# A change to a kernel

A Trainium2 kernel in raw Bass. Each change is traced through the code before it is run; then its result is given, and at the end why.

## The inputs

From the reference program:

~~~python
D_MODEL = 1024
BATCH = 1
SEQ = 128
DEPTH = 2
DEC_BATCH = 1
DEC_SEQ = 256
PAST_LEN = 128
GRID_W = 64
N_MIXERS = 2
N_MLSTM_LAYERS = (DEPTH + 1) // 2
N_ATTN_LAYERS = DEPTH // 2
EPS = 1e-6
M_HEADS = 4
M_DQK = D_MODEL // (2 * M_HEADS)
M_DV = D_MODEL // M_HEADS
M_CHUNK = 128
M_CONV_W = 3
M_QK_DIM = 2 * M_HEADS * M_DQK
M_V_DIM = M_HEADS * M_DV
M_IN_DIM = M_QK_DIM + M_V_DIM + M_V_DIM + 4 * M_HEADS
M_F_BIAS_LO = 3.0
M_F_BIAS_HI = 6.0
A_HEADS = 16
A_KV_HEADS = 4
A_HEAD_DIM = D_MODEL // A_HEADS
A_ROPE_AXIS = A_HEAD_DIM // 2
ROPE_THETA = 10000.0
Q_BLOCK = 128
A_QKV_DIM = (A_HEADS + 2 * A_KV_HEADS) * A_HEAD_DIM
P_HEADS = 8
P_NKEYS = 128
P_NEXPERTS = P_NKEYS * P_NKEYS
P_DKEY = 256
P_TOPK = 16
P_TOKEN_BLOCK = 128
kernel_name = 'hybrid_mlstm_gqa_peer_diffusion_step'
~~~

The reference program's inputs, by name, type and shape:

~~~text
x_prompt: float32 [1, 128, 1024]
x_sample: float32 [1, 256, 1024]
state_mlstm_C: float32 [1, 1, 2, 4, 128, 256]
state_mlstm_n: float32 [1, 1, 2, 4, 128]
state_mlstm_m: float32 [1, 1, 2, 4]
cache_attn_k: float32 [1, 1, 4, 128, 64]
cache_attn_v: float32 [1, 1, 4, 128, 64]
c: float32 [1, 1024]
c_ctx: float32 [1024]
ada_w: float32 [2, 1024, 6144]
ada_b: float32 [2, 6144]
norm_g: float32 [2, 2, 1024]
final_g: float32 [1024]
mlstm_w_in: float32 [1, 1024, 3088]
mlstm_conv_w: float32 [1, 3, 1024]
mlstm_conv_b: float32 [1, 1024]
mlstm_gate_b: float32 [1, 16]
mlstm_head_g: float32 [1, 1024]
mlstm_w_out: float32 [1, 1024, 1024]
attn_w_qkv: float32 [1, 1024, 1536]
attn_q_g: float32 [1, 64]
attn_k_g: float32 [1, 64]
attn_w_out: float32 [1, 1024, 1024]
peer_w_q: float32 [2, 1024, 2048]
peer_subkeys: float32 [2, 8, 2, 128, 128]
peer_u: float32 [2, 16384, 1024]
peer_v: float32 [2, 16384, 1024]
~~~

## The kernel

This version passes the check below. Parts that the changes do not touch are left out, as marked.

~~~python
import concourse.bass as bass
from concourse import mybir
from contextlib import ExitStack
import numpy as np
F32 = mybir.dt.float32
U32 = mybir.dt.uint32
ALU = mybir.AluOpType
ACT = mybir.ActivationFunctionType
AX = mybir.AxisListType
P = 128
D = 1024
KC = D // P
EPS = 1e-6
DEPTH = 2
MH, DQK, DV = 4, 128, 256
KSCALE = DQK ** -0.5
AH, AKV, HD = 16, 4, 64
ASCALE = HD ** -0.5
QKV = (AH + 2 * AKV) * HD
PH, NKEYS, TOPK = 8, 128, 16
NSETS = 2 * PH
EXPERTS = NKEYS * NKEYS
SLOTS = PH * TOPK
GS = 2
GROUPS = SLOTS // GS
QUARTERS = 4
QH = PH // QUARTERS
RING = 6
WC = 256
WRING = 3
BANKS = 6
NEG = -1.0e30
SIDE_PLACES = [(0, 1, 3, 4, 5), (1, 3, 5), (1, 3, 5), (0, 1, 3, 4, 5), (1, 3, 5), (1, 3, 5)]
BLOCKS = {"P": [0], "S": [1, 2]}
COND = [0, 1, 1]
SMALL, _at = {}, 0
for _name, _n in [("ident", P), ("ones", P), ("tri", 2 * P), ("mask", 2 * P), ("iota", TOPK), ("pick", 2),
                  ("cos", 2 * 32), ("sin", 2 * 32), ("cond", 2 * KC), ("ada_b", DEPTH * 48),
                  ("norm_g", DEPTH * 2 * KC), ("final_g", KC), ("head_g", KC), ("conv_w", 3 * KC),
                  ("conv_b", KC), ("gate_b", 16), ("q_g", HD), ("k_g", HD), ("m0", 8), ("w_gate", KC * 16)]:
    SMALL[_name] = (_at, _n)
    _at += _n
NSMALL = _at
def plan():
    def norm(l, w, g):
        for b in BLOCKS[g]:
            yield ("NORM", l, w, b)
            yield ("NT", l, w, b)
    def mlstm(g):
# ... lines 50 to 67 left out
    def attention(g):
        nb = len(BLOCKS[g])
        yield from norm(1, 0, g)
        yield from (("AQKV", g, h) for h in range(3))
        if g == "S":
            yield ("AC", g)
        yield from (("AN", g, b) for b in range(nb))
        yield from (("AT", g, b) for b in range(nb))
        yield from (("AS", g, b, kv) for b in range(nb) for kv in range(AKV))
        yield ("T2", 1, g)
        yield from (("OUT", 1, g, h) for h in range(2))
    def choice(l, g, b, quarters, queries):
        for q in quarters:
            if queries:
                yield ("PQ", l, g, q)
            yield from ((k, l, g, b, q) for k in ("PS", "PT", "PC", "PG"))
    def cost(s):
        both = "S" in s
        return {"MLQK": 13, "MLV": 13, "MLO": 13, "OUT": 13, "PQ": 13, "AQKV": 13, "AS": 11, "MOD": 10}.get(s[0], 0) / (2 - both) \
            or {"MLA": 8, "MLG": 8, "MLN": 10, "PS": 4, "PC": 5, "PG": 7, "PT": 5, "AN": 15, "CONV": 6, "NT": 4}.get(s[0], 6)
# ... lines 88 to 103 left out
    def between(steps, extra):
        for s in steps:
            if s in extra:
                yield extra[s]
            yield s
# ... lines 109 to 131 left out
PLAN = list(plan())
FIRST_SCORES = ("PS", 0, "P", 0, 0)
# ... lines 134 to 186 left out
MOD_ROWS, MOD_COLUMNS = (0, 1, 3, 5), (2, 4, 6, 7)
def weight_tiles(s, A):
    k = s[0]
    def cols(w, first, n, per):
        return [(w[first + j], per * (j + 1) - 1) for j in range(n)]
    if k == "MOD":
# ... lines 193 to 209 left out
def weight_loads(A):
    loads, turns, free_at, tiles = [], {}, {}, 0
    last_early = PLAN.index(("PS", 0, "P", 0, QUARTERS - 1))
    for i, s in enumerate(PLAN):
        for src, last in weight_tiles(s, A):
            n = len(loads)
            place = n % (WRING + RING * GS) if i <= last_early else n % WRING
            turns[place] = turns.get(place, 0) + 1
            loads.append((src, place, turns[place], free_at.get(place, 0)))
            free_at[place] = tiles + last + 1
        tiles += len(psum_tiles(s))
    return loads, free_at
ACT_ENDS = ("INIT", "CONV")
IDLE = {"P": ("INIT", "NORM", "CONV", "MLN", "PT", "PC", "PG", "AN", "FIN", "YOUT"), "A": ("PT", "PC", "OUT", "FIN"),
        "D": ("INIT", "MLQK", "PQ", "AQKV", "T2", "AC", "GATE", "FG")}
def dve_ends(s):
    return s[0] in ("MLV", "MLG", "MLB", "MLN", "MLO", "OUT", "PT", "PC", "PG", "AN", "FIN", "YOUT", "NORM") \
        or (s[0] == "MOD" and s[2] in (1, 4))
def needed(i, who):
    s = PLAN[i]
    def after(*kinds):
        return max(j for j in range(i) if PLAN[j][0] in kinds) + 1
# ... lines 232 to 246 left out
def has_side(order, ring):
    return ring in SIDE_PLACES[order]
def side_sums(n):
    return sum(has_side(g // GROUPS, g % RING) for g in range(n))
def trunk(nc, A, O):
    ctx = ExitStack()
    with ctx:
        def sb(name, shape, dt=F32):
            return ctx.enter_context(nc.sbuf_tensor(name, shape, dt))
        def sem(name):
            return ctx.enter_context(nc.semaphore(name))
# ... lines 258 to 262 left out
        small = sb("small", [P, NSMALL])
        diag = sb("diag", [P, RING * GS, P])
        eidx = sb("eidx", [P, 3, SLOTS], U32)
        gate = sb("gate", [P, 3, SLOTS])
        act_in = sb("act_in", [P, RING, GS])
        act_out = sb("act_out", [P, RING, GS])
        wv = sb("wv", [P, RING, GS])
        cs = sb("cs", [P, KC, 32])
        side = sb("side", [P, D])
        modT = sb("modT", [P, DEPTH, 48, 2])
        gain = sb("gain", [P, DEPTH, 2, KC, 2])
        mod_rows = sb("mod_rows", [P, 2, WC])
        st = sb("st", [P, 256])
        ARENA = 8220
        arena = sb("arena", [P, ARENA])
        def cst(name):
            a, n = SMALL[name]
            return small[:, a:a + n]
        ident, ones = cst("ident"), cst("ones")
        tri = cst("tri").rearrange("p (d n) -> p d n", d=2)
        mask = cst("mask").rearrange("p (d n) -> p d n", d=2)
        norm_g = cst("norm_g").rearrange("p (l w k) -> p l w k", l=DEPTH, w=2)
        ada_b = cst("ada_b").rearrange("p (l n) -> p l n", l=DEPTH)
        conv_w = cst("conv_w").rearrange("p (f j) -> p f j", j=3)
        w_gate = cst("w_gate").rearrange("p (k n) -> p k n", k=KC)
        def area(at, *shape):
            n = 1
            for v in shape:
                n *= v
            assert at + n <= ARENA, (at, shape)
            a = arena[:, at:at + n]
            if len(shape) == 2:
                a = a.rearrange("p (a b) -> p a b", b=shape[1])
            if len(shape) == 3:
                a = a.rearrange("p (a b c) -> p a b c", b=shape[1], c=shape[2])
            return a, at + n
        xn, at = area(0, D)
        raw, _ = area(at, KC, 2 * P + 2)
        hm, _ = area(at, 2, D)
        at += KC * (2 * P + 2)
        cv, at = area(at, KC, 2 * P)
        va, at = area(at, 2, MH, DV + 1)
        Cst, at = area(at, MH, DV + 1)
        W = xn[:, 0:512].rearrange("p (h n) -> p h n", n=P)
        WT = xn[:, 512:1024].rearrange("p (h n) -> p h n", n=P)
# ... lines 308 to 311 left out
        def normed(s):
            return xb[:, 1, :] if s[1:3] == (0, 0) and s[3] > 0 else xn
        qkv, at = area(D, 2, QKV)
        qTa, at = area(at, AH // 2, 2 * P)
        kTa, at = area(at, AKV, 3 * P)
        kdup, at = area(at, AKV, 2, HD)
# ... lines 318 to 321 left out
        qTp, at = area(D, NSETS, 2 * P)
        sc, at = area(at, NSETS, NKEYS)
        cand, at = area(at, PH // 2, TOPK * TOPK)
        top1 = Nflat[:, 0:256].rearrange("p (s k) -> p s k", k=TOPK)
        i1f = Nflat[:, 256:512].rearrange("p (s k) -> p s k", k=TOPK)
        topc = Nflat[:, 512:640].rearrange("p (s k) -> p s k", k=TOPK)
        pij = Nflat[:, 640:896].rearrange("p (a s) -> p a s", a=2)
        i1u = xn[:, 0:256].bitcast(U32).rearrange("p (s k) -> p s k", k=TOPK)
        posu = xn[:, 256:384].bitcast(U32).rearrange("p (s k) -> p s k", k=TOPK)
        piju = xn[:, 384:640].bitcast(U32).rearrange("p (a s) -> p a s", a=2)
        e12 = xn[:, 640:896].rearrange("p (a s) -> p a s", a=2)
        def cols(a, n):
            return st[:, a:a + n]
        ssq, ms, sd, rstd = (cols(i * 20, 20) for i in range(4))
        ig = cols(80, 16).rearrange("p (b d h) -> p b d h", b=2, d=2)
        nlf = cols(96, 16).rearrange("p (b d h) -> p b d h", b=2, d=2)
        bt = cols(112, 32).rearrange("p (b n) -> p b n", b=2)
        rcol = cols(144, 16).rearrange("p (b d h) -> p b d h", b=2, d=2)
        mst = cols(160, 8).rearrange("p (d h) -> p d h", d=2)
        rall, rmx, nMp = cols(168, 4), cols(172, 4), cols(176, 4)
        t12, ae = cols(180, 8), cols(188, 8)
        dww, dw = cols(196, 8), cols(204, 8)
        den, rden = cols(212, 4), cols(216, 4)
        mpp = cols(220, 4)
        smx, nsmx, rsum, rrs = cols(224, 4), cols(228, 4), cols(232, 4), cols(236, 4)
        gsum, grec = cols(240, 8), cols(248, 8)
        gtmp = xn[:, 0:128].rearrange("p (a n) -> p a n", a=4)
        gates_all = gtmp[:, 0].rearrange("p (b n) -> p b n", b=2)
        acc = ctx.enter_context(nc.psum_tensor("acc", [P, D], F32))
        banks = [ctx.enter_context(nc.psum_tensor(f"bank{i}", [P, 512], F32)) for i in range(BANKS)]
        inputs_in = sem("inputs_in")
        w_in = [sem(f"weights_in{i}") for i in range(WRING + RING * GS)]
        loads, last_use = weight_loads(A)
        rows_in = [sem(f"rows_in{i}") for i in range(RING * GS)]
        tile_full = sem("tile_full")
        act_freed, dve_freed = sem("act_emptied_tile"), sem("dve_emptied_tile")
        freed = {"A": act_freed, "D": dve_freed}
        act_step, dve_step = sem("act_step"), sem("dve_step")
        act_chain, dve_chain = sem("act_chain"), sem("dve_chain")
# ... lines 361 to 366 left out
        tops, top_exp, experts_chosen = sem("tops"), sem("top_exp"), sem("experts_chosen")
# ... lines 368 to 382 left out
            def begin(i):
                place["first"] = before[i][0]
                s = PLAN[i]
                if s[0] in (*IDLE[who], "GROUPS") or (s[0] == "PS" and who == "A" and s[4]):
                    return 0, 0, 0, 0, 0
                counts = before[needed(i, who)]
                return (0, counts[1], 0, 0, 0) if s[0] == "PS" and who == "P" else counts
            def tile(j):
                return banks[(place["first"] + j) % BANKS]
            def full(j):
                return place["first"] + j + 1
            def by(j):
                return freed[owner[place["first"] + j][0]]
            def emptied(j):
                return owner[place["first"] + j][1]
            def next_of(sem, k=1):
                key = id(sem)
                seen[key] = seen.get(key, 0) + k
                return seen[key]
            def one():
                place["chain"] += 1
                return 1
            def noted():
                return place["chain"]
            return begin, tile, full, by, emptied, next_of, one, noted
        def weight_place(i):
            return wt[:, i, :] if i < WRING else rows[:, i - WRING, :]
        def tok(b):
            return slice(b * P, (b + 1) * P)
        GORDER = [(0, 0), (0, 1), (0, 2), (1, 0), (1, 1), (1, 2)]
# ... lines 413 to 416 left out
            def straight(g0, g1):
                for g in range(g0, g1):
                    n = base + g
                    body(order, n, g * GS, n % RING, n // RING, g)
# ... lines 421 to 436 left out
        def _(sp):
            sp.dma_start(small[:], A["small"]).then_inc(inputs_in, 16)
            sp.dma_start(x[:, 0, :], A["x_prompt"][0]).then_inc(inputs_in, 16)
            sp.dma_start(x[:, 1:3, :], A["x_sample"][0].rearrange("(b p) n -> p b n", p=P)).then_inc(inputs_in, 16)
            for src, place, turn, free in loads:
                if free:
                    sp.wait_ge(tile_full, free)
                sp.dma_start(weight_place(place)[:, 0:src.shape[1]], src).then_inc(w_in[place], 16)
        @block.gpsimd
        def _(pool):
            for n, (l, b) in enumerate(GORDER):
                for g in range(n * GROUPS, (n + 1) * GROUPS):
                    if g % (GROUPS // QUARTERS) == 0:
                        pool.wait_ge(experts_chosen, g // (GROUPS // QUARTERS) + 1)
                    if g >= RING:
                        pool.wait_ge(summed, g - RING + 1)
# ... lines 453 to 465 left out
            begin, tile, full, by, emptied, next_of, one, noted = places("P")
            used = [0]
            def open_tile(j):
                if full(j) > BANKS:
                    pe.wait_ge(by(j - BANKS), emptied(j - BANKS))
                return tile(j)
            def mm(out, lhsT, rhs, start, stop):
                return nc.tensor.matmul(out, lhsT, rhs, start=start, stop=stop)
            def weights():
                _, place, turn, _ = loads[used[0]]
                used[0] += 1
                pe.wait_ge(w_in[place], 16 * turn)
                return weight_place(place).rearrange("p (k n) -> p k n", k=KC)
            def product(out, lhs, rhs):
                for k in range(KC):
                    last = mm(out, lhs(k), rhs(k), k == 0, k == KC - 1)
                return last
            def transposes(out, ins):
                for i, a in enumerate(ins):
                    last = nc.tensor.transpose(out[:, i * P:(i + 1) * P], a, ident)
                return last
            def by_token(n_tiles, blocks):
                for j in range(n_tiles):
                    w = weights()
                    for b in range(blocks):
                        t = open_tile(j * blocks + b)
                        product(t[:, 0:WC], lambda k: hT[:, k, tok(b)], lambda k: w[:, k, :]).then_inc(tile_full, 1)
            def by_feature(n_tokens):
                for j in range(2):
                    w = weights()
                    for i in range(2):
                        t = open_tile(2 * j + i)
                        product(t[:, 0:n_tokens], lambda k: w[:, k, i * P:(i + 1) * P],
                                lambda k: hT[:, k, 0:n_tokens]).then_inc(tile_full, 1)
            def on_all_partitions(j, column):
                for i in range(2):
                    t = open_tile(j + i)
                    for k in range(4):
                        last = mm(t[:, k * P:(k + 1) * P], column(4 * i + k).to_broadcast([P, P]), ident, True, True)
                    last.then_inc(tile_full, 1)
            def add_up(order, n, ring, first):
                pe.wait_ge(diags, n + 1)
                for j in range(GS - has_side(order, ring)):
                    r = ring * GS + j
                    for h in range(2):
                        last = nc.tensor.matmul(acc[:, h * 512:(h + 1) * 512], diag[:, r, :],
                                                rows[:, r, D + h * 512:D + (h + 1) * 512],
                                                start=first and j == 0, stop=True, skip_group_check=True)
                last.then_inc(summed, 1)
            def group(order, n, slot, ring, turn, g):
                if g == 2 and n >= GROUPS:
                    pe.wait_ge(sum_read, n // GROUPS)
                if g is None or g >= 2:
                    add_up(order, n - 2, (ring - 2) % RING, g == 2)
            def last_groups(order, n):
                add_up(order, n - 2, (n - 2) % RING, False)
                add_up(order, n - 1, (n - 1) % RING, False)
# ... lines 523 to 648 left out
                    def values(i):
                        pe.wait_ge(by(4 + i), emptied(4 + i))
                        for c in range(nk):
                            v = vc[:, kv, :] if nk == 3 and c == 0 else \
                                qkv[:, c - (nk == 3), (AH + AKV + kv) * HD:(AH + AKV + kv + 1) * HD]
                            last = mm(out[:, i * HD:(i + 1) * HD], pTa[i % 2][:, c * P:(c + 1) * P], v,
                                      c == 0, c == nk - 1)
                        return last
# ... lines 657 to 670 left out
        def _(act):
            begin, tile, full, by, emptied, next_of, one, noted = places("A")
            sent = {"stored": 0, "state_out": 0}
            def f(out, in_, func, **kw):
                return nc.scalar.activation(out, in_, func, **kw)
            def copy_tile(j, out, n=512, view=None):
                act.wait_ge(tile_full, full(j))
                t = tile(j)[:, 0:n]
                f(out, view(t) if view else t, ACT.Copy).then_inc(act_freed, 1)
            def rsqrt_parts(src, out=xn):
                f(out, src, ACT.Square, accum_out=ssq[:, 0:1]).then_inc(squares, 1)
                act.wait_ge(mean_sq, next_of(mean_sq))
                f(sd[:, 0:1], ms[:, 0:1], ACT.Sqrt).then_inc(root, 1)
            def diagonals(order, n, ring):
                act.wait_ge(weighted, n + 1)
                for j in range(GS - has_side(order, ring)):
                    last = f(diag[:, ring * GS + j, :], ident, ACT.Copy, scale=wv[:, ring, j:j + 1])
                last.then_inc(diags, 1)
            def group(order, n, slot, ring, turn, g):
                act.wait_ge(dots, n + 1)
                f(act_out[:, ring, :], act_in[:, ring, :], ACT.Gelu).then_inc(gelus, 1)
                if g != 0:
                    diagonals(order, n - 1, (ring - 1) % RING)
            def last_groups(order, n):
                diagonals(order, n - 1, (n - 1) % RING)
            def store(out, in_):
                act.dma_start(out, in_).then_inc(stored, 16)
                sent["stored"] += 1
            act.wait_ge(inputs_in, 48)
            for n_entry in in_order("A"):
# ... lines 701 to 757 left out
                elif k == "MLG":
                    n = 8 * len(BLOCKS[s[1]])
                    act.wait_ge(abs_gate, next_of(abs_gate))
                    f(gtmp[:, 2, 0:n], gtmp[:, 1, 0:n], ACT.Exp, scale=-1.0).then_inc(act_chain, one())
                    act.wait_ge(act_chain, noted())
                    f(gtmp[:, 3, 0:n], gtmp[:, 2, 0:n], ACT.Ln, bias=1.0).then_inc(soft_gate, 1)
                elif k == "MLA":
                    _, g, d, b = s
# ... lines 766 to 770 left out
                    act.wait_ge(maxima, next_of(maxima))
                    f(ae, t12, ACT.Exp).then_inc(act_chain, one())
                    for h in range(MH):
                        last = f(W[:, h, :], W[:, h, :], ACT.Exp, bias=nMp[:, h:h + 1])
# ... lines 775 to 783 left out
                elif k == "MLC":
                    _, g, d, b = s
                    act.wait_ge(carry_in, next_of(carry_in))
                    f(dw, dww, ACT.Exp).then_inc(carry_exp, 1)
                    if g == "P":
                        act.wait_ge(by(MH), emptied(MH))
# ... lines 790 to 819 left out
                elif k == "PQ":
                    _, l, g, q = s
                    n = P * len(BLOCKS[g])
                    for i in range(4):
                        copy_tile(i, qTp[:, 4 * q + i, 0:n], n)
                elif k == "PS":
                    _, l, g, b, part = s
                    for i in range(2 * (part == 0)):
                        copy_tile(1 + i, xb[:, GORDER.index((l, BLOCKS[g][b])) % 2, i * 512:(i + 1) * 512])
                elif k == "PG":
                    tc = topc[:, s[4] * QH:(s[4] + 1) * QH, :]
                    act.wait_ge(tops, next_of(tops))
                    f(tc, tc, ACT.Exp).then_inc(top_exp, 1)
                elif k == "AQKV":
                    _, g, third = s
                    nb = len(BLOCKS[g])
                    for j in range(2):
                        for b in range(nb):
                            c = (2 * third + j) * WC
                            copy_tile(j * nb + b, qkv[:, b, c:c + WC], WC)
                elif k == "AN":
                    _, g, b = s
                    act.wait_ge(mean_sq, next_of(mean_sq))
                    f(sd[:], ms[:], ACT.Sqrt).then_inc(root, 1)
                    if g == "P":
# ... lines 845 to 858 left out
                    copy_tile(2, kTa[:, :, tok(b + (g == "S"))], 512, lambda t: t.rearrange("p (v n) -> p v n", n=P))
                elif k == "AS":
                    _, g, b, kv = s
                    n = P if g == "P" else 3 * P
                    for i in range(4):
# ... lines 864 to 866 left out
                        f(prA[i][:, 0:n], t[:, 0:n], ACT.Exp, bias=nsmx[:, i:i + 1], scale=ASCALE,
                                   accum_out=rsum[:, i:i + 1]).then_inc(act_freed, 1)
                elif k == "GATE":
                    for i in range(2):
# ... lines 871 to 882 left out
        def _(dve):
            begin, tile, full, by, emptied, next_of, one, noted = places("D")
            V = nc.vector
            def bc(ap, n):
                return ap.unsqueeze(len(ap.shape)).to_broadcast([*ap.shape, n])
            def rsqrt(n, width):
                V.tensor_scalar(ms[:, 0:n], ssq[:, 0:n], 1.0 / width, EPS, ALU.mult, ALU.add).then_inc(mean_sq, 1)
                dve.wait_ge(root, next_of(root))
                V.reciprocal(rstd[:, 0:n], sd[:, 0:n]).then_inc(dve_chain, one())
                dve.wait_ge(dve_chain, noted())
            def top16(vals, idx, srcs):
                sets = range(len(srcs))
                for e in sets:
                    V.max(vals[:, e, 0:8], srcs[e]).then_inc(dve_chain, one())
                dve.wait_ge(dve_chain, noted())
                for e in sets:
                    V.max_index(idx[:, e, 0:8], vals[:, e, 0:8], srcs[e]).then_inc(dve_chain, one())
                dve.wait_ge(dve_chain, noted())
                for e in sets:
                    V.match_replace(srcs[e], vals[:, e, 0:8], srcs[e], NEG).then_inc(dve_chain, one())
                dve.wait_ge(dve_chain, noted())
                for e in sets:
                    V.max(vals[:, e, 8:16], srcs[e]).then_inc(dve_chain, one())
                dve.wait_ge(dve_chain, noted())
                for e in sets:
                    last = V.max_index(idx[:, e, 8:16], vals[:, e, 8:16], srcs[e])
                    if e < len(srcs) - 1:
                        last.then_inc(dve_chain, one())
                last.then_inc(dve_step, 1)
            def weigh(b, n, slot, ring):
                dve.wait_ge(gelus, n + 1)
                g = gate[:, b, slot:slot + GS] if isinstance(slot, int) else gate[:, b, bass.ds(slot, GS)]
                V.tensor_tensor(wv[:, ring, :], act_out[:, ring, :], g, ALU.mult).then_inc(weighted, 1)
            def add_up(n, ring):
                dve.wait_ge(weighted, n + 1)
                V.scalar_tensor_tensor(side[:], rows[:, ring * GS + GS - 1, D:2 * D], wv[:, ring, GS - 1:GS], side[:],
                                       ALU.mult, ALU.add).then_inc(side_summed, 1)
            def group(b, place):
                def body(order, n, slot, ring, turn, g):
# ... lines 922 to 936 left out
            def last_groups(b):
                def body(order, n):
                    weigh(b, n - 1, SLOTS - GS, (n - 1) % RING)
                    if has_side(order, (n - 1) % RING):
                        add_up(n - 1, (n - 1) % RING)
                return body
            V.memset(cs[:], 0.0).then_inc(zeroed, 1)
            dve.wait_ge(inputs_in, 48)
            for n_entry in in_order("D"):
# ... lines 946 to 1068 left out
                elif k == "MLB":
                    _, g, d, b = s
                    for h in range(MH):
# ... lines 1072 to 1077 left out
                        else:
# ... lines 1079 to 1081 left out
                            dve.wait_ge(by(h), emptied(h))
                    V.tensor_scalar(den, Nn[:, :, DV], -1.0, None, ALU.mult).then_inc(dve_chain, one())
                    dve.wait_ge(dve_chain, noted())
                    V.tensor_tensor(den, den, Nn[:, :, DV], ALU.max).then_inc(dve_chain, one())
                    dve.wait_ge(dve_chain, noted())
                    V.tensor_tensor(den, den, ae[:, 4:8], ALU.max).then_inc(dve_chain, one())
                    dve.wait_ge(dve_chain, noted())
                    V.reciprocal(rden, den).then_inc(dve_chain, one())
                    dve.wait_ge(dve_chain, noted())
                    out = hm[:, b, :].rearrange("p (h v) -> p h v", v=DV)
                    if d == 0:
                        V.tensor_tensor(out, Nn[:, :, 0:DV], bc(rden, DV), ALU.mult).then_inc(dve_step, 1)
                    else:
                        V.tensor_tensor(Nn[:, :, 0:DV], Nn[:, :, 0:DV], bc(rden, DV), ALU.mult).then_inc(dve_chain, one())
                        dve.wait_ge(dve_chain, noted())
                        V.tensor_tensor(out, out, Nn[:, :, 0:DV], ALU.add).then_inc(dve_step, 1)
                elif k == "MLC":
                    _, g, d, b = s
                    V.tensor_tensor(mpp, mst[:, d, :], rall, ALU.max).then_inc(dve_chain, one())
                    dve.wait_ge(dve_chain, noted())
                    V.tensor_tensor(dww[:, 0:4], mst[:, d, :], mpp, ALU.subtract).then_inc(dve_chain, one())
                    dve.wait_ge(dve_chain, noted())
                    V.tensor_tensor(dww[:, 4:8], rcol[:, b, d, :], mpp, ALU.subtract).then_inc(carry_in, 1)
                    V.tensor_tensor(mst[:, d, :], mpp, bt[:, b, 8 + 4 * d:12 + 4 * d], ALU.subtract).then_inc(dve_chain, one())
                    dve.wait_ge(dve_chain, noted())
                    dve.wait_ge(carry_exp, next_of(carry_exp))
                    V.tensor_scalar(dw[:, 4:8], dw[:, 4:8], KSCALE, None, ALU.mult).then_inc(dve_chain, one())
                    dve.wait_ge(dve_chain, noted())
                    dve.wait_ge(tile_full, full(0))
                    t = tile(0)
                    V.tensor_tensor(W, t[:].rearrange("p (h n) -> p h n", n=P), bc(dw[:, 4:8], P), ALU.mult).then_inc(dve_freed, 1)
                    if g == "P" and d == 1:
                        dve.wait_ge(state_out, 48)
# ... lines 1115 to 1123 left out
                elif k == "MLN":
                    if s[1] == "P":
                        dve.wait_ge(state_out, 96)
                    for b in range(len(BLOCKS[s[1]])):
                        h4 = hm[:, b, :].rearrange("p (h v) -> p h v", v=DV)
                        V.tensor_tensor(Nn[:, :, 0:DV], h4, h4, ALU.mult).then_inc(dve_chain, one())
                        dve.wait_ge(dve_chain, noted())
                        V.tensor_reduce(ssq[:, 0:MH], Nn[:, :, 0:DV], AX.X, ALU.add).then_inc(dve_chain, one())
                        dve.wait_ge(dve_chain, noted())
                        rsqrt(MH, DV)
# ... lines 1134 to 1167 left out
                elif k == "PS":
                    n = slice(2 * QH * s[4], 2 * QH * (s[4] + 1))
                    dve.wait_ge(tile_full, full(0))
                    V.tensor_copy(sc[:, n, :], tile(0)[:].rearrange("p (e n) -> p e n", n=NKEYS)).then_inc(dve_freed, 1)
                elif k == "PT":
                    q = s[4]
                    n = slice(2 * QH * q, 2 * QH * (q + 1))
                    top16(top1[:, n, :], i1u[:, n, :], [sc[:, e, :] for e in range(n.start, n.stop)])
                elif k == "PC":
                    q = s[4]
                    n = slice(QH * q, QH * (q + 1))
                    t2 = top1.rearrange("p (h a) k -> p h a k", a=2)[:, n]
                    c4 = cand[:, 0:QH, :].rearrange("p h (i j) -> p h i j", j=TOPK)
                    V.tensor_tensor(c4, bc(t2[:, :, 0, :], TOPK),
                                           t2[:, :, 1, :].unsqueeze(2).to_broadcast([P, QH, TOPK, TOPK]), ALU.add).then_inc(dve_chain, one())
                    dve.wait_ge(dve_chain, noted())
                    top16(topc[:, n, :], posu[:, n, :], [cand[:, h, :] for h in range(QH)])
                elif k == "PG":
                    _, l, g, b, part = s
                    blk = BLOCKS[g][b]
                    nh = QH
                    heads = slice(part * nh, (part + 1) * nh)
                    n = slice(part * nh * TOPK, (part + 1) * nh * TOPK)
                    tc = topc[:, heads, :]
                    V.tensor_copy(gsum[:, 0:nh], tc[:, :, 0]).then_inc(dve_chain, one())
                    dve.wait_ge(dve_chain, noted())
                    V.tensor_tensor(tc, tc, bc(gsum[:, 0:nh], TOPK), ALU.subtract).then_inc(tops, 1)
                    pos = posu.rearrange("p h k -> p (h k)")[:, n]
                    V.tensor_scalar(piju[:, 0, n], pos, 4, None, ALU.logical_shift_right).then_inc(dve_chain, one())
                    V.tensor_scalar(piju[:, 1, n], pos, 15, None, ALU.bitwise_and).then_inc(dve_chain, one())
                    keys = i1f[:, 2 * part * nh:2 * (part + 1) * nh, :]
                    V.tensor_copy(keys, i1u[:, 2 * part * nh:2 * (part + 1) * nh, :]).then_inc(dve_chain, one())
                    dve.wait_ge(dve_chain, noted())
                    V.tensor_copy(pij[:, :, n], piju[:, :, n]).then_inc(dve_chain, one())
                    dve.wait_ge(dve_chain, noted())
                    place_of = [cand[:, 0:nh, :].rearrange("p a b -> p (a b)"), sc[:, 2 * part * nh:2 * (part + 1) * nh, :].rearrange("p a b -> p (a b)")]
                    keys = keys.rearrange("p (h a) k -> p h a k", a=2)
                    slots = nh * TOPK
                    for a in range(2):
                        V.tensor_tensor(place_of[a].rearrange("p (s e) -> p s e", e=TOPK), bc(pij[:, a, n], TOPK),
                                             cst("iota").unsqueeze(1).to_broadcast([P, slots, TOPK]), ALU.is_equal).then_inc(dve_chain, one())
                    dve.wait_ge(dve_chain, noted())
                    for a in range(2):
                        hot4 = place_of[a].rearrange("p (h s e) -> p h s e", h=nh, e=TOPK)
                        V.tensor_tensor(hot4, hot4, keys[:, :, a, :].unsqueeze(2).to_broadcast([P, nh, TOPK, TOPK]), ALU.mult).then_inc(dve_chain, one())
                    dve.wait_ge(dve_chain, noted())
                    for a in range(2):
                        V.tensor_reduce(e12[:, a, n], place_of[a].rearrange("p (s e) -> p s e", e=TOPK), AX.X, ALU.add).then_inc(dve_chain, one())
                    dve.wait_ge(dve_chain, noted())
                    V.scalar_tensor_tensor(e12[:, 0, n], e12[:, 0, n], float(NKEYS), e12[:, 1, n], ALU.mult, ALU.add).then_inc(dve_chain, one())
                    dve.wait_ge(dve_chain, noted())
                    V.tensor_scalar(eidx[:, blk, n], e12[:, 0, n], float(l * EXPERTS), None, ALU.add).then_inc(experts_chosen, 1)
                    dve.wait_ge(top_exp, next_of(top_exp))
                    V.tensor_reduce(gsum[:, 0:nh], tc, AX.X, ALU.add).then_inc(dve_chain, one())
                    dve.wait_ge(dve_chain, noted())
                    V.reciprocal(grec[:, 0:nh], gsum[:, 0:nh]).then_inc(dve_chain, one())
                    dve.wait_ge(dve_chain, noted())
                    V.tensor_tensor(gate[:, blk, n].rearrange("p (h k) -> p h k", k=TOPK), tc, bc(grec[:, 0:nh], TOPK), ALU.mult)\
                        .then_inc(dve_step, 1)
                elif k == "AN":
                    _, g, b = s
                    heads = AH + AKV
                    w = qkv[:, b, 0:heads * HD]
                    w3 = w.rearrange("p (h n) -> p h n", n=HD)
                    V.tensor_tensor(sq20, w, w, ALU.mult).then_inc(dve_chain, one())
                    dve.wait_ge(dve_chain, noted())
                    V.tensor_reduce(ssq, sq20.rearrange("p (h n) -> p h n", n=HD), AX.X, ALU.add).then_inc(dve_chain, one())
                    dve.wait_ge(dve_chain, noted())
                    rsqrt(heads, HD)
                    V.tensor_tensor(w3, w3, bc(rstd, HD), ALU.mult).then_inc(dve_chain, one())
                    dve.wait_ge(dve_chain, noted())
                    V.tensor_tensor(w3[:, 0:AH], w3[:, 0:AH], cst("q_g").unsqueeze(1).to_broadcast([P, AH, HD]), ALU.mult).then_inc(dve_chain, one())
                    dve.wait_ge(dve_chain, noted())
                    last = V.tensor_tensor(w3[:, AH:], w3[:, AH:], cst("k_g").unsqueeze(1).to_broadcast([P, AKV, HD]), ALU.mult)
# ... lines 1242 to 1245 left out
                    else:
# ... lines 1247 to 1250 left out
                        for a in range(2):
# ... lines 1252 to 1256 left out
                            V.tensor_tensor(t1, x1, ss, ALU.mult).then_inc(dve_chain, one())
                            V.tensor_tensor(t2, x2, ss, ALU.mult).then_inc(dve_chain, one())
                            dve.wait_ge(dve_chain, noted())
                            V.tensor_tensor(x1, x1, cc, ALU.mult).then_inc(dve_chain, one())
                            V.tensor_tensor(x2, x2, cc, ALU.mult).then_inc(dve_chain, one())
                            dve.wait_ge(dve_chain, noted())
                            V.tensor_tensor(x1, x1, t2, ALU.subtract).then_inc(dve_chain, one())
                            last = V.tensor_tensor(x2, x2, t1, ALU.add)
                            if a == 0:
# ... lines 1266 to 1268 left out
                elif k == "AT":
                    _, g, b = s
                    keys = qkv[:, b, AH * HD:(AH + AKV) * HD].rearrange("p (v n) -> p v n", n=HD)
                    V.tensor_copy(kdup[:, :, 0, :], keys).then_inc(dve_chain, one())
                    dve.wait_ge(dve_chain, noted())
                    V.tensor_copy(kdup[:, :, 1, :], keys).then_inc(key_pairs, 1)
                elif k == "AS":
                    _, g, b, kv = s
                    n = P if g == "P" else 3 * P
                    for i in range(4):
                        dve.wait_ge(tile_full, full(i))
                        t = tile(i)
                        V.tensor_reduce(smx[:, i:i + 1], t[:, 0:n], AX.X, ALU.max).then_inc(dve_chain, one())
                        dve.wait_ge(dve_chain, noted())
                        V.tensor_scalar(nsmx[:, i:i + 1], smx[:, i:i + 1], -ASCALE, None, ALU.mult).then_inc(row_max, 1)
                    for i in range(4):
                        dve.wait_ge(tile_full, full(4 + i))
                        t = tile(4 + i)
                        V.tensor_copy(pTa[i % 2][:, 0:n], t[:, 0:n]).then_inc(dve_freed, 1)
                    V.reciprocal(rrs, rsum).then_inc(dve_chain, one())
                    dve.wait_ge(dve_chain, noted())
                    dve.wait_ge(tile_full, full(8))
                    t = tile(8)
                    o = qkv[:, b, kv * 4 * HD:(kv * 4 + 4) * HD].rearrange("p (h n) -> p h n", n=HD)
                    V.tensor_tensor(o, t[:, 0:4 * HD].rearrange("p (h n) -> p h n", n=HD), bc(rrs, HD), ALU.mult).then_inc(dve_freed, 1)
                elif k == "FIN":
                    _, l, b = s
                    dve.wait_ge(summed, (GORDER.index((l, b)) + 1) * GROUPS)
                    dve.wait_ge(side_summed, side_sums((GORDER.index((l, b)) + 1) * GROUPS))
                    V.tensor_tensor(xn, acc[:], side[:], ALU.add).then_inc(sum_read, 1)
                    dve.wait_ge(sum_read, next_of(sum_read))
                    V.tensor_tensor(xn, xn, gbc, ALU.mult).then_inc(dve_chain, one())
                    dve.wait_ge(dve_chain, noted())
                    V.tensor_tensor(x[:, b, :], x[:, b, :], xn, ALU.add).then_inc(dve_step, 1)
                elif k == "YOUT":
                    b = s[1]
# ... lines 1305 to 1309 left out
_OUTS = [("y_prompt", (1, 128, 1024)), ("y_sample", (1, 256, 1024)), ("new_C", (1, 1, 2, 4, 128, 256)),
         ("new_n", (1, 1, 2, 4, 128)), ("new_m", (1, 1, 2, 4)), ("new_k", (1, 1, 4, 128, 64)), ("new_v", (1, 1, 4, 128, 64))]
def small_inputs(v):
    f = np.float32
    s = np.arange(P)
    def by_feature(a):
        return np.ascontiguousarray(a).reshape(-1, P).T
    def everywhere(a):
        return np.broadcast_to(np.ascontiguousarray(a).reshape(1, -1), (P, a.size))
    half = HD // 4
    inv = 10000.0 ** (-np.arange(half, dtype=f) / half)
    t = np.arange(2 * P)
    ang = np.concatenate([(t // 64).astype(f)[:, None] * inv, (t % 64).astype(f)[:, None] * inv], -1).astype(f)
    rope = lambda a: a.astype(f).reshape(2, P, 32).transpose(1, 0, 2).reshape(P, 64)
    upto, since = s[:, None] <= s[None, :], s[:, None] >= s[None, :]
    parts = {
        "ident": np.eye(P, dtype=f), "ones": np.ones((P, P), f),
        "tri": np.concatenate([upto, since], 1).astype(f),
        "mask": np.where(np.concatenate([since, upto], 1), 0.0, NEG).astype(f),
        "pick": (s[:, None] % 32 == np.arange(2)).astype(f), "iota": everywhere(np.arange(TOPK, dtype=f)), "cos": rope(np.cos(ang)), "sin": rope(np.sin(ang)),
        "cond": np.stack([v["c_ctx"].reshape(P, KC), v["c"].reshape(P, KC)], -1).reshape(P, 2 * KC),
        "ada_b": by_feature(v["ada_b"]), "norm_g": by_feature(v["norm_g"]), "final_g": by_feature(v["final_g"]),
        "head_g": by_feature(v["mlstm_head_g"]),
        "conv_w": v["mlstm_conv_w"][0].reshape(3, KC, P).transpose(2, 1, 0).reshape(P, 3 * KC),
        "conv_b": by_feature(v["mlstm_conv_b"]), "gate_b": everywhere(v["mlstm_gate_b"]),
        "q_g": everywhere(v["attn_q_g"]), "k_g": everywhere(v["attn_k_g"]), "m0": everywhere(v["state_mlstm_m"]),
        "w_gate": v["mlstm_w_in"][0, :, 3072:].reshape(KC, P, 16).transpose(1, 0, 2).reshape(P, KC * 16),
    }
    return np.ascontiguousarray(np.concatenate([parts[n] for n in SMALL], 1))
def tiles_of(w):
    layers, _, n = w.shape
    w = w.reshape(layers, KC, P, n // WC, WC).transpose(0, 3, 2, 1, 4)
    return np.ascontiguousarray(w).reshape(layers * (n // WC), P, KC * WC)
def kernel(**inputs):
# ... lines 1344 to 1353 left out
    keys = v["peer_subkeys"].reshape(DEPTH, QUARTERS, 2 * QH * NKEYS, P)
# ... lines 1355 to 1357 left out
    A = {n: nc.dram_tensor(f"in_{n}", a.shape, mybir.dt.from_np(a.dtype), kind="ExternalInput").ap() for n, a in arrays.items()}
    O = {n: nc.dram_tensor(f"out_{n}", shape, F32, kind="ExternalOutput").ap() for n, shape in _OUTS}
# ... lines 1360 to 1363 left out
~~~

## The check

Each version is built for the chip and then run in the instruction-level simulator with its race detector on. The run must end, and the outputs must be finite and agree with the reference within bounds. A version can fail by a data race, a semaphore race, a deadlock, NaN or inf, wrong values, a read of memory that it has not written, or a refusal by the build. The simulator fills memory that was never written with NaN and refuses most reads of bytes that still belong to an earlier tile.

## Change 1, to the kernel above

~~~diff
--- before.py
+++ after.py
@@ -30,11 +30,16 @@
 WRING = 3
 BANKS = 6
 NEG = -1.0e30
+PAIRS = [(0, 1, 16), (1, 3, 8), (4, 4, 3), (8, 8, 1)]
+assert all(j < w for i0, n, w in PAIRS for i in range(i0, i0 + n) for j in range(TOPK) if (i + 1) * (j + 1) <= TOPK)
+NPAIRS = sum(n * w for _, n, w in PAIRS)
+PAIR_STARTS = np.cumsum([0] + [w for _, n, w in PAIRS for _ in range(n)])[:TOPK]
+PACK = 64
 SIDE_PLACES = [(0, 1, 3, 4, 5), (1, 3, 5), (1, 3, 5), (0, 1, 3, 4, 5), (1, 3, 5), (1, 3, 5)]
 BLOCKS = {"P": [0], "S": [1, 2]}
 COND = [0, 1, 1]
 SMALL, _at = {}, 0
-for _name, _n in [("ident", P), ("ones", P), ("tri", 2 * P), ("mask", 2 * P), ("iota", TOPK), ("pick", 2),
+for _name, _n in [("ident", P), ("ones", P), ("tri", 2 * P), ("mask", 2 * P), ("iota", TOPK), ("starts", TOPK), ("strides", TOPK), ("pick", 2),
                   ("cos", 2 * 32), ("sin", 2 * 32), ("cond", 2 * KC), ("ada_b", DEPTH * 48),
                   ("norm_g", DEPTH * 2 * KC), ("final_g", KC), ("head_g", KC), ("conv_w", 3 * KC),
                   ("conv_b", KC), ("gate_b", 16), ("q_g", HD), ("k_g", HD), ("m0", 8), ("w_gate", KC * 16)]:
@@ -272,7 +277,7 @@
         modT = sb("modT", [P, DEPTH, 48, 2])
         gain = sb("gain", [P, DEPTH, 2, KC, 2])
         mod_rows = sb("mod_rows", [P, 2, WC])
-        st = sb("st", [P, 256])
+        st = sb("st", [P, 240])
         ARENA = 8220
         arena = sb("arena", [P, ARENA])
         def cst(name):
@@ -344,7 +349,7 @@
         den, rden = cols(212, 4), cols(216, 4)
         mpp = cols(220, 4)
         smx, nsmx, rsum, rrs = cols(224, 4), cols(228, 4), cols(232, 4), cols(236, 4)
-        gsum, grec = cols(240, 8), cols(248, 8)
+        gsum, grec = cols(224, 2 * QH), cols(224 + 2 * QH, QH)
         gtmp = xn[:, 0:128].rearrange("p (a n) -> p a n", a=4)
         gates_all = gtmp[:, 0].rearrange("p (b n) -> p b n", b=2)
         acc = ctx.enter_context(nc.psum_tensor("acc", [P, D], F32))
@@ -829,7 +834,9 @@
                 elif k == "PG":
                     tc = topc[:, s[4] * QH:(s[4] + 1) * QH, :]
                     act.wait_ge(tops, next_of(tops))
-                    f(tc, tc, ACT.Exp).then_inc(top_exp, 1)
+                    for h in range(QH):
+                        last = f(tc[:, h, :], tc[:, h, :], ACT.Exp, bias=gsum[:, h:h + 1], accum_out=gsum[:, QH + h:QH + h + 1])
+                    last.then_inc(top_exp, 1)
                 elif k == "AQKV":
                     _, g, third = s
                     nb = len(BLOCKS[g])
@@ -1177,11 +1184,14 @@
                     q = s[4]
                     n = slice(QH * q, QH * (q + 1))
                     t2 = top1.rearrange("p (h a) k -> p h a k", a=2)[:, n]
-                    c4 = cand[:, 0:QH, :].rearrange("p h (i j) -> p h i j", j=TOPK)
-                    V.tensor_tensor(c4, bc(t2[:, :, 0, :], TOPK),
-                                           t2[:, :, 1, :].unsqueeze(2).to_broadcast([P, QH, TOPK, TOPK]), ALU.add).then_inc(dve_chain, one())
-                    dve.wait_ge(dve_chain, noted())
-                    top16(topc[:, n, :], posu[:, n, :], [cand[:, h, :] for h in range(QH)])
+                    at = 0
+                    for i0, m, w in PAIRS:
+                        c4 = cand[:, 0:QH, at:at + m * w].rearrange("p h (i j) -> p h i j", j=w)
+                        V.tensor_tensor(c4, bc(t2[:, :, 0, i0:i0 + m], w),
+                                        t2[:, :, 1, 0:w].unsqueeze(2).to_broadcast([P, QH, m, w]), ALU.add).then_inc(dve_chain, one())
+                        at += m * w
+                    dve.wait_ge(dve_chain, noted())
+                    top16(topc[:, n, :], posu[:, n, :], [cand[:, h, 0:NPAIRS] for h in range(QH)])
                 elif k == "PG":
                     _, l, g, b, part = s
                     blk = BLOCKS[g][b]
@@ -1189,38 +1199,48 @@
                     heads = slice(part * nh, (part + 1) * nh)
                     n = slice(part * nh * TOPK, (part + 1) * nh * TOPK)
                     tc = topc[:, heads, :]
-                    V.tensor_copy(gsum[:, 0:nh], tc[:, :, 0]).then_inc(dve_chain, one())
-                    dve.wait_ge(dve_chain, noted())
-                    V.tensor_tensor(tc, tc, bc(gsum[:, 0:nh], TOPK), ALU.subtract).then_inc(tops, 1)
+                    V.tensor_scalar(gsum[:, 0:nh], tc[:, :, 0], -1.0, None, ALU.mult).then_inc(tops, 1)
+                    dve.wait_ge(tops, next_of(tops))
                     pos = posu.rearrange("p h k -> p (h k)")[:, n]
-                    V.tensor_scalar(piju[:, 0, n], pos, 4, None, ALU.logical_shift_right).then_inc(dve_chain, one())
-                    V.tensor_scalar(piju[:, 1, n], pos, 15, None, ALU.bitwise_and).then_inc(dve_chain, one())
+                    V.tensor_copy(pij[:, 0, n], pos).then_inc(dve_chain, one())
                     keys = i1f[:, 2 * part * nh:2 * (part + 1) * nh, :]
                     V.tensor_copy(keys, i1u[:, 2 * part * nh:2 * (part + 1) * nh, :]).then_inc(dve_chain, one())
                     dve.wait_ge(dve_chain, noted())
-                    V.tensor_copy(pij[:, :, n], piju[:, :, n]).then_inc(dve_chain, one())
-                    dve.wait_ge(dve_chain, noted())
-                    place_of = [cand[:, 0:nh, :].rearrange("p a b -> p (a b)"), sc[:, 2 * part * nh:2 * (part + 1) * nh, :].rearrange("p a b -> p (a b)")]
                     keys = keys.rearrange("p (h a) k -> p h a k", a=2)
                     slots = nh * TOPK
-                    for a in range(2):
-                        V.tensor_tensor(place_of[a].rearrange("p (s e) -> p s e", e=TOPK), bc(pij[:, a, n], TOPK),
-                                             cst("iota").unsqueeze(1).to_broadcast([P, slots, TOPK]), ALU.is_equal).then_inc(dve_chain, one())
-                    dve.wait_ge(dve_chain, noted())
-                    for a in range(2):
-                        hot4 = place_of[a].rearrange("p (h s e) -> p h s e", h=nh, e=TOPK)
-                        V.tensor_tensor(hot4, hot4, keys[:, :, a, :].unsqueeze(2).to_broadcast([P, nh, TOPK, TOPK]), ALU.mult).then_inc(dve_chain, one())
-                    dve.wait_ge(dve_chain, noted())
-                    for a in range(2):
-                        V.tensor_reduce(e12[:, a, n], place_of[a].rearrange("p (s e) -> p s e", e=TOPK), AX.X, ALU.add).then_inc(dve_chain, one())
-                    dve.wait_ge(dve_chain, noted())
-                    V.scalar_tensor_tensor(e12[:, 0, n], e12[:, 0, n], float(NKEYS), e12[:, 1, n], ALU.mult, ALU.add).then_inc(dve_chain, one())
-                    dve.wait_ge(dve_chain, noted())
-                    V.tensor_scalar(eidx[:, blk, n], e12[:, 0, n], float(l * EXPERTS), None, ALU.add).then_inc(experts_chosen, 1)
+                    packed = top1[:, 2 * part * nh:(2 * part + 1) * nh, :]
+                    V.scalar_tensor_tensor(packed, keys[:, :, 0, :], float(NKEYS * PACK),
+                                           cst("strides").unsqueeze(1).to_broadcast([P, nh, TOPK]), ALU.mult, ALU.add).then_inc(dve_chain, one())
+                    place_of = [cand[:, 0:nh, :].rearrange("p a b -> p (a b)"), sc[:, 2 * part * nh:2 * (part + 1) * nh, :].rearrange("p a b -> p (a b)")]
+                    V.tensor_tensor(place_of[0].rearrange("p (s e) -> p s e", e=TOPK), bc(pij[:, 0, n], TOPK),
+                                    cst("starts").unsqueeze(1).to_broadcast([P, slots, TOPK]), ALU.is_ge).then_inc(dve_chain, one())
+                    dve.wait_ge(dve_chain, noted())
+                    V.scalar_tensor_tensor(packed[:, :, 1:], keys[:, :, 0, 0:TOPK - 1], float(-NKEYS * PACK), packed[:, :, 1:],
+                                           ALU.mult, ALU.add).then_inc(dve_chain, one())
+                    dve.wait_ge(dve_chain, noted())
+                    hot = [place_of[a].rearrange("p (h s e) -> p h s e", h=nh, e=TOPK) for a in range(2)]
+                    V.tensor_tensor(hot[0], hot[0], packed.unsqueeze(2).to_broadcast([P, nh, TOPK, TOPK]), ALU.mult).then_inc(dve_chain, one())
+                    dve.wait_ge(dve_chain, noted())
+                    V.tensor_reduce(e12[:, 0, n], place_of[0].rearrange("p (s e) -> p s e", e=TOPK), AX.X, ALU.add).then_inc(dve_chain, one())
+                    dve.wait_ge(dve_chain, noted())
+                    V.tensor_copy(piju[:, 0, n], e12[:, 0, n]).then_inc(dve_chain, one())
+                    dve.wait_ge(dve_chain, noted())
+                    V.tensor_scalar(piju[:, 1, n], piju[:, 0, n], PACK - 1, None, ALU.bitwise_and).then_inc(dve_chain, one())
+                    dve.wait_ge(dve_chain, noted())
+                    V.tensor_tensor(pij[:, 1, n], pos, piju[:, 1, n], ALU.subtract).then_inc(dve_chain, one())
+                    dve.wait_ge(dve_chain, noted())
+                    V.tensor_tensor(place_of[1].rearrange("p (s e) -> p s e", e=TOPK), bc(pij[:, 1, n], TOPK),
+                                    cst("iota").unsqueeze(1).to_broadcast([P, slots, TOPK]), ALU.is_equal).then_inc(dve_chain, one())
+                    V.scalar_tensor_tensor(e12[:, 0, n], e12[:, 0, n], float(l * EXPERTS * PACK), piju[:, 1, n],
+                                           ALU.add, ALU.subtract).then_inc(dve_chain, one())
+                    dve.wait_ge(dve_chain, noted())
+                    V.tensor_tensor(hot[1], hot[1], keys[:, :, 1, :].unsqueeze(2).to_broadcast([P, nh, TOPK, TOPK]), ALU.mult).then_inc(dve_chain, one())
+                    dve.wait_ge(dve_chain, noted())
+                    V.tensor_reduce(e12[:, 1, n], place_of[1].rearrange("p (s e) -> p s e", e=TOPK), AX.X, ALU.add).then_inc(dve_chain, one())
+                    dve.wait_ge(dve_chain, noted())
+                    V.scalar_tensor_tensor(eidx[:, blk, n], e12[:, 0, n], 1.0 / PACK, e12[:, 1, n], ALU.mult, ALU.add).then_inc(experts_chosen, 1)
                     dve.wait_ge(top_exp, next_of(top_exp))
-                    V.tensor_reduce(gsum[:, 0:nh], tc, AX.X, ALU.add).then_inc(dve_chain, one())
-                    dve.wait_ge(dve_chain, noted())
-                    V.reciprocal(grec[:, 0:nh], gsum[:, 0:nh]).then_inc(dve_chain, one())
+                    V.reciprocal(grec[:, 0:nh], gsum[:, nh:2 * nh]).then_inc(dve_chain, one())
                     dve.wait_ge(dve_chain, noted())
                     V.tensor_tensor(gate[:, blk, n].rearrange("p (h k) -> p h k", k=TOPK), tc, bc(grec[:, 0:nh], TOPK), ALU.mult)\
                         .then_inc(dve_step, 1)
@@ -1326,7 +1346,9 @@
         "ident": np.eye(P, dtype=f), "ones": np.ones((P, P), f),
         "tri": np.concatenate([upto, since], 1).astype(f),
         "mask": np.where(np.concatenate([since, upto], 1), 0.0, NEG).astype(f),
-        "pick": (s[:, None] % 32 == np.arange(2)).astype(f), "iota": everywhere(np.arange(TOPK, dtype=f)), "cos": rope(np.cos(ang)), "sin": rope(np.sin(ang)),
+        "pick": (s[:, None] % 32 == np.arange(2)).astype(f), "iota": everywhere(np.arange(TOPK, dtype=f)),
+        "starts": everywhere(PAIR_STARTS.astype(f)), "strides": everywhere(np.diff(PAIR_STARTS, prepend=0).astype(f)),
+        "cos": rope(np.cos(ang)), "sin": rope(np.sin(ang)),
         "cond": np.stack([v["c_ctx"].reshape(P, KC), v["c"].reshape(P, KC)], -1).reshape(P, 2 * KC),
         "ada_b": by_feature(v["ada_b"]), "norm_g": by_feature(v["norm_g"]), "final_g": by_feature(v["final_g"]),
         "head_g": by_feature(v["mlstm_head_g"]),
~~~

### Trace

1. The hunks, in order.
 - Constants: PAIRS, its assert, NPAIRS, PAIR_STARTS and PACK; `SMALL` gains "starts" and "strides", 16 columns each.
 - `st` goes from 256 to 240 columns.
 - `gsum` becomes `st` columns 224..227 and `grec` 228..229, over `smx` and `nsmx`.
 - ACT "PG": one Exp per head, with bias from `gsum` and `accum_out` into `gsum`; `top_exp` follows the last.
 - DVE "PC": 60 candidates in four blocks of `cand`, in place of 256.
 - DVE "PG": new index decoding through `packed` (over `top1`), `pij`, `piju`, `e12`, `cand` and `sc`; `tops` is now also waited on by DVE.
 - Host: "starts" and "strides" added to `parts`.

2. Constants. The widths are 16, 8 (three rows), 3 (four rows), 1 (eight rows), so NPAIRS = 16+24+12+8 = 60. The assert: i=1 needs j ≤ 7 with w=8; i=4 needs j ≤ 2 with w=3; i=8 needs j=0 with w=1; it holds. The cumsum cut to 16 gives 0,16,24,32,40,43,46,49,52,...,59. `np.diff(..., prepend=0)` gives 0,16,8,8,8,3,3,3,3,1,...,1. Both `parts` entries have 16 columns, matching `SMALL`, and `SMALL`'s own order drives the concatenation.

3. Space. `small` grows by 128 B and `st` shrinks by 64 B, a net 64 B per partition. The buffers at lines 258 to 262 are left out, so the total cannot be formed. The highest remaining `st` user shown is `rrs = cols(236, 4)`, which ends exactly at 240.

4. Candidates in PC. Is any true top-16 pair dropped? A pair with (i+1)(j+1) > 16 is dominated by at least 16 pairs including itself, and the rows are sorted, so the dropped values add nothing beyond ties. The shapes: first block at=0, m=1, w=16, output [P,2,1,16]; second at=16, m=3, w=8; third at=40, m=4, w=3; last at=52, m=8, w=1, ending at 60. Each operand has three free dims. The four writes are disjoint, each takes `one()`, and `dve.wait_ge(dve_chain, noted())` follows all of them. `top16` then reads only `cand[:, h, 0:NPAIRS]`, all written. Columns 60..255 are not read before `place_of[0]` writes all 512 elements. The local `at` and `m` live in the DVE function; the arena cursor's printed uses are in the enclosing scope, where `area(at, ...)` is called, so they keep their value.

5. Start of PG. `gsum[:, 0:nh]` = -topc[..., 0] with `then_inc(tops, 1)`. DVE waits on `tops` with its own `next_of`, one per PG; ACT counts its own likewise. The printed increments of `tops` are this one alone. Could ACT overwrite `tc` while DVE reads it? ACT starts only after that same increment, and DVE next touches `tc` after `top_exp`. This pair is ordered. The last index write of `top16` signals `dve_step`; the step-entry waits are in left-out lines, and the new code reads `pos` at the same place in the step, after a wait on a later DVE instruction.

6. ACT. For h=0 and 1: exp(tc - max), in place on 16 columns, sum into `gsum` column 2+h. Bias columns 0..1 and sum columns 2..3 are disjoint. `[P,1]` bias is legal, and the ScalarE page of the Trainium skill states that the accumulator output adds the fp32 results along the free dim; AS and `rsqrt_parts` already form such sums per instruction. The increment sits on the second activation only. Can h=0 be unfinished? The Trainium skill's PSUM page states that ScalarE queues are strict FIFO, and the increment is attached to the producing engine instruction. DVE then inverts `gsum[:, 2:4]` after `top_exp`; the removed reduce and its wait produced the same sum.

7. Aliasing of `smx` and `nsmx`. PG after AS: ACT reads `nsmx` in its Exps; could DVE write `grec` early? In AS DVE waits for `full(4..7)` and `full(8)`, the products of those exponentials, before leaving, so all four ACT reads precede. AS after PG: ACT's reads and writes of `gsum` precede `top_exp`, which DVE waited for; the reciprocal is waited for through `dve_chain`. The read of `grec` by the final multiply is followed on DVE by the next step, whose first write to `nsmx` comes after a `tile_full` wait, a reduce and a chain wait on that later DVE instruction. No open pair appears. Between two PGs, ACT's accumulator write waits for the new `tops`, which DVE issues after the earlier reciprocal's chain wait.

8. Decoding. `packed` = key·8192 + stride, covering sets 4·part and 4·part+1, whose `top1` values PC of the same quarter has finished reading. After a wait, `packed[e]` loses 8192·key[e-1] for e ≥ 1, read from `keys` and not from the overwritten region. The mask is `pos >= starts[e]`. Position 45: starts 0,16,24,32,40,43 are passed, so i=5; the telescoped sum is 8192·key[5] + 43. The maximum is 127·8192 + 59 = 1,040,443, under 2^24, so fp32 sums are exact. Position 0 gives key[0]·8192; position 59 gives i=15, start 59.

9. The rest. `piju[0]` takes the exact integer; `& 63` gives 43; `pij[1]` = 45-43 = 2, nonnegative. `hot[1]` selects key 2 of the second set. `e12[0]` + l·1,048,576 - 43 stays below 2^24; times 1/64 gives 128·key + 16384·l exactly, plus `e12[1]`, written to `eidx` as U32. Mixed U32 and F32 inputs are converted on read, as the Trainium skill's VectorE page states for integer operands; the bitwise operation has U32 on both sides, as the shift it replaces had.

10. Waits inside the chain. Each producer (`packed`, mask, product, reduce, copy, and, subtract, is_equal, second product, second reduce) has a chain wait before its reader. The is_equal and the in-place `e12[0]` update share one wait and touch different memory. `place_of[1]` is `sc[:, 4part:4part+4]`, 512 elements, done with since PT. All new operands are SBUF fp32 or U32 starting at partition 0, so no cross-quadrant pair arises.

11. Weighing. No step ended in a fault. The riskiest new access is `gsum`/`grec` over `smx`/`nsmx`, closed by the `tile_full` waits in AS and by `dve.wait_ge(top_exp, next_of(top_exp))`. What remains open is the unprinted space total, with 64 B of growth, and the unprinted entry waits. The forecast is a pass.

Verdict before the run: it passes the check (chance of passing: 83 in 100).

### Result

The version passed the check. It also gave the right result on a Trainium2 chip.

## Why change 1 passed

A near version failed with a data race:

~~~text
RaceCondition: Single-core race (core 0)
READ(arena) without proper synchronization with prior op WRITE(arena) which is DVE instruction #198, but this READ is only synchronized with DVE instructions through #197.
Prior Instruction I-12403 : DVE MaxIndex out=[dt.uint32@arena_set+280:[[8220, 128], [1, 8]]] in=[dt.float32@Nn_set+536:[[1028, 128], [1, 8]], dt.float32@arena_set+7424:[[8220, 128], [1, 60]]]  update:S[dve_step]++1
Current Instruction I-12411 : DVE TensorCopy out=[dt.float32@Nn_set+640:[[1028, 128], [1, 32]]] in=[dt.uint32@arena_set+256:[[8220, 128], [1, 32]]]  update:S[dve_chain]++1
~~~

From that version to this one:

~~~diff
--- before.py
+++ after.py
@@ -1201,4 +1201,5 @@
                     tc = topc[:, heads, :]
                     V.tensor_scalar(gsum[:, 0:nh], tc[:, :, 0], -1.0, None, ALU.mult).then_inc(tops, 1)
+                    dve.wait_ge(tops, next_of(tops))
                     pos = posu.rearrange("p h k -> p (h k)")[:, n]
                     V.tensor_copy(pij[:, 0, n], pos).then_inc(dve_chain, one())
~~~

The weak place is the start of DVE's "PG". The last instruction of `top16` is a `max_index` into `posu` that increments only `dve_step`, not `dve_chain`, so no chain wait inside `top16` covers it. The new code then reads `posu` almost at once, through `V.tensor_copy(pij[:, 0, n], pos)`.

The line that keeps it right is `dve.wait_ge(tops, next_of(tops))`. The `tensor_scalar` that increments `tops` stands after that `max_index` in DVE's queue. The Trainium skill's PSUM page states that the VectorE queue is strict FIFO and that an engine-attached update fires on completion. A wait on the later instruction therefore covers the earlier one.

The near version lacks exactly that line. Its message names the pair: `MaxIndex` I-12403, which updates `dve_step`, writes arena+280 for 8 columns; `TensorCopy` I-12411 reads arena+256 for 32 columns, up to 287, synchronized only through #197 while the write is #198.

The passing kernel before the change was protected by the `dve.wait_ge(dve_chain, noted())` after `V.tensor_copy(gsum[:, 0:nh], tc[:, :, 0])`, which the change removed. That such a wait is required follows from the message, and the Trainium skill's VectorE page agrees: DRAIN does not make a same-engine read-after-write safe.

The trace in hindsight. The forecast was right. The deciding place is step 5, and it reached the line only in part: "after a wait on a later DVE instruction" is the true reason, but the step did not quote `dve.wait_ge(tops, next_of(tops))` as that wait. It said the entry waits are left out, and step 11 kept them open; the near version's race shows that those waits do not cover this read, so the `tops` wait does.

Step 11 named `gsum`/`grec` over `smx`/`nsmx` as the riskiest access; the race that was seen was on `posu`.

The recounts hold: 60 pairs, 1,040,443, 64 B of net growth. The space doubt is settled by the build. Step 4's bound is loose: the argument needs at least 17 pairs including the pair itself, which (i+1)(j+1) > 16 does give.

To carry over. When a change to a DVE sequence removes a same-engine wait, check which earlier write whose own increment went to another semaphore was covered by it, and whether a new wait on a later instruction of that engine stands before the first read.
